# A change to a kernel

A Trainium2 kernel in Tile. Each change is traced through the code before it is run; then its result is given, and at the end why.

## The inputs

From the reference program:

~~~python
D_MODEL = 1024
BATCH = 1
SEQ = 512
DEPTH = 2
HEAD_DIM = 64
ROPE_DIM = HEAD_DIM // 4
ROPE_THETA = 500000.0
Q_BLOCK = 128
NEG_INF = -1e30
RMS_EPS = 1e-6
NSA_HEADS = 4
NSA_CMP_LEN = 32
NSA_CMP_STRIDE = 16
NSA_CMP_HIDDEN = 128
NSA_SEL_LEN = 64
NSA_SEL_TOPK = 16
NSA_WINDOW = 512
NSA_FORCE_SCORE = 1e4
DIL_PATTERNS = ((128, 1), (512, 4), (2048, 16))
DIL_HEADS_PER_GROUP = 2
DIL_HEADS = DIL_HEADS_PER_GROUP * len(DIL_PATTERNS)
FOX_HEADS = 6
D_FF = 2816
NSA_Q_W = NSA_HEADS * HEAD_DIM
NSA_KV_W = 6 * HEAD_DIM
NSA_GATE_W = 3 * NSA_HEADS
DIL_W = DIL_HEADS * HEAD_DIM
DIL_OUT_W = DIL_HEADS_PER_GROUP * HEAD_DIM
FOX_W = FOX_HEADS * HEAD_DIM
IN_WIDTHS = (NSA_Q_W, NSA_KV_W, NSA_GATE_W, 3 * DIL_W, 3 * FOX_W, FOX_HEADS, 3 * D_MODEL)
IN_COLS = sum(IN_WIDTHS)
kernel_name = 'hybrid_nsa_dilated_fox_macaron_block'
_drawn_inputs = setup_inputs
def setup_inputs(seed: int = 0) -> dict:
    key = jax.random.key(seed)
    ks = jax.random.split(key, 17)
    L, D = DEPTH, D_MODEL
    def nrm(k, shape, scale):
        return jax.random.normal(k, shape, jnp.float32) * scale
    return {
        'x': nrm(ks[0], (BATCH, SEQ, D), 1.0),
        'c': nrm(ks[1], (BATCH, D), 1.0),
        'ada_w': nrm(ks[2], (L, D, 9 * D), 0.5 * D ** -0.5),
        'ada_b': nrm(ks[3], (L, 9 * D), 0.02),
        'norm_g': 1.0 + nrm(ks[4], (L, 3, D), 0.05),
        'final_norm_g': 1.0 + nrm(ks[5], (D,), 0.05),
        'ffn_w_in': nrm(ks[6], (L, 2, D, 2 * D_FF), D ** -0.5),
        'ffn_w_out': nrm(ks[7], (L, 2, D_FF, D), D_FF ** -0.5),
        'mix_w_in': nrm(ks[8], (L, D, IN_COLS), D ** -0.5),
        'nsa_cmp_pe': nrm(ks[9], (L, 2, NSA_CMP_LEN, HEAD_DIM), 0.1),
        'nsa_cmp_w1': nrm(ks[10], (L, 2, NSA_CMP_LEN * HEAD_DIM, NSA_CMP_HIDDEN), (NSA_CMP_LEN * HEAD_DIM) ** -0.5),
        'nsa_cmp_w2': nrm(ks[11], (L, 2, NSA_CMP_HIDDEN, HEAD_DIM), NSA_CMP_HIDDEN ** -0.5),
        'fox_f_bias': jax.random.uniform(ks[12], (L, FOX_HEADS), jnp.float32, 1.0, 6.0),
        'br_w_nsa': nrm(ks[13], (L, NSA_Q_W, D), NSA_Q_W ** -0.5),
        'br_w_dil': nrm(ks[14], (L, DIL_OUT_W, D), DIL_OUT_W ** -0.5),
        'br_w_fox': nrm(ks[15], (L, FOX_W, D), FOX_W ** -0.5),
        'mix_w_out': nrm(ks[16], (L, D, D), D ** -0.5),
    }
def setup_inputs(seed=0):
    import zlib
    import numpy as np
    out = dict(_drawn_inputs(seed))
    spreads = {}
    factors = {'ada_b': 2.703, 'norm_g': 3.174, 'nsa_cmp_pe': 8.0}
    for name, (base, spread) in spreads.items():
        noise = np.random.default_rng([zlib.crc32(name.encode()), seed]).standard_normal(out[name].shape)
        drawn = base * np.exp(spread * noise) if base else spread * noise
        out[name] = jnp.asarray(drawn.astype(out[name].dtype))
    for name, factor in factors.items():
        out[name] = (out[name] * factor).astype(out[name].dtype)
    return out
~~~

## The kernel

This version passes the check below. Parts that the changes do not touch are left out, as marked.

~~~python
from contextlib import ExitStack
import numpy as np
import concourse.bass as bass
import concourse.tile as tile
from concourse import mybir
# ... lines 6 to 12 stand in the diff
P = 128
D = 1024
S = 512
L = 2
FF = 2816
NK = D // P
NT = S // P
NF = FF // P
HF = NF // 2
NEG = -1e30
EPS = 1e-6
SCALE = 0.125
# ... lines 25 to 28 left out
def _constants():
# ... lines 30 to 44 left out
    oneh = np.zeros((P, 6))
    oneh[np.arange(6), np.arange(6)] = oneh[32 + np.arange(6), np.arange(6)] = 1.0
# ... lines 47 to 49 left out
    at, off = {}, 0
    for k, v in cols.items():
        at[k] = (off, off + v.shape[1])
# ... lines 53 to 56 left out
SW = 4 * 274
def f32(ap):
    return ap.bitcast(F32)
# ... lines 60 to 80 left out
    br_b,
    br_c,
    mix_out,
    out,
):
    nc = tc.nc
    V, A, G, T = nc.vector, nc.scalar, nc.gpsimd, nc.tensor
# ... lines 88 to 93 stand in the diff
    ps_s = ctx.enter_context(tc.tile_pool(name="ps_s", bufs=2, space=bass.MemoryType.PSUM))
    ps_t = ctx.enter_context(tc.tile_pool(name="ps_t", bufs=2, space=bass.MemoryType.PSUM))
    ps_o = ctx.enter_context(tc.tile_pool(name="ps_o", bufs=2, space=bass.MemoryType.PSUM))
    def g(dt=F32, name="g", tag="g"):
        return gen.tile([P, 512], dt, tag=tag, name=name, bufs=BUFS[tag])
    def st(cols=4, name="st"):
        return small.tile([P, cols], F32, tag=f"st{cols}", name=name, bufs=12)
    def bank(pool, tag):
        return pool.tile([P, 512], F32, tag=tag, name=tag)
    def mm():
        return bank(ps_mm, "mm")
    def ss():
        return bank(ps_s, "s")
    def tt():
        return bank(ps_t, "t")
    now = [0.0]
    def mul(o, w, x, start, stop):
        T.matmul(o, w, x, start=start, stop=stop)
        now[0] += max(256, o.free_size()) / 2400
    def tpose(o, x):
        T.transpose(o, x, ident)
        now[0] += 0.11
    def sub(o, a, b):
        V.tensor_tensor(o, a, b, ALU.subtract)
    def split(hi, lo, src):
        A.copy(hi, src)
        sub(lo, src, f32(hi))
    cst = keep.tile([P, _NCONST], F32, name="cst")
    nc.sync.dma_start(cst, consts)
    def C(name):
# ... lines 124 to 130 stand in the diff
    nc.sync.dma_start(cond, c_row.to_broadcast([P, D]))
    A.activation(cond, cond, AF.Silu)
    ng = keep.tile([P, L * 3 * NK], F32, name="ng")
# ... lines 134 to 141 stand in the diff
        hi = slabs.tile([P, SW], F32R, tag="hi", name="hi", bufs=4)
        lo = slabs.tile([P, SW], F32R, tag="lo", name="lo", bufs=4)
        split(hi[:, :cols], lo[:, :cols], raw[:, :cols])
        return hi, lo
    def wk(slab_, k):
        return slab_[0][:, k * P : k * P + P], slab_[1][:, k * P : k * P + P]
    mods = []
    for l in range(L):
        m = keep.tile([P, 72], F32, name=f"mod{l}")
        b = keep.tile([P, 72], F32, name=f"adab{l}")
        nc.sync.dma_start(b, ada_b[l])
        for j in (1, 4, 7):
            V.tensor_scalar(b[:, j * 8 : j * 8 + 8], b[:, j * 8 : j * 8 + 8], 1.0, None, ALU.add)
        mods.append((m, b))
    def ada(l, j, k):
        m, b = mods[l]
        raw = slabs.tile([P, SW], F32, tag="raw", name="raw", bufs=3)
        nc.sync.dma_start(raw[:, :D], ada_w[l, j, k])
        col = slice(j * 8 + k, j * 8 + k + 1)
        V.scalar_tensor_tensor(raw[:, :D], raw[:, :D], 1.0, cond, ALU.mult, ALU.mult, accum_out=m[:, col])
        if j % 3 == 0:
            V.tensor_tensor(m[:, col], m[:, col], b[:, col], ALU.add)
        elif j % 3 == 1:
            gi = (l * 3 + j // 3) * NK + k
            V.scalar_tensor_tensor(m[:, col], m[:, col], b[:, col], ng[:, gi : gi + 1], ALU.add, ALU.mult)
        else:
            V.tensor_scalar(m[:, col], m[:, col], b[:, col], 0.5, ALU.add, ALU.mult)
    def do(jobs, n=1):
        for _ in range(min(n, len(jobs))):
            ada(*jobs.pop(0))
    def mod(l, j, k):
        return mods[l][0][:, j * 8 + k : j * 8 + k + 1]
    HALVES = (slice(0, 256), slice(256, 512))
    ALL = (slice(0, 512),)
    def square(acc, k, cs):
        if k == 0:
            A.activation(acc[:, cs], h[k][:, cs], AF.Square)
        else:
# ... lines 180 to 187 stand in the diff
        ms = st(4, "ms")
# ... lines 189 to 210 stand in the diff
            mul(ps, wh, xh, i == 0, False)
            mul(ps, wh, xl, False, False)
            mul(ps, wl, xh, False, i == n - 1)
            yield 0
# ... lines 215 to 249 stand in the diff
            def load(f):
                i = f - half * HF
                tag = "st" if i < 7 else "y"
                hid.append((g(F32R, "hh", tag), g(F32R, "hl", tag)))
                do(jobs)
                return slab(w_in[l, s, f, 0]), slab(w_in[l, s, f, 1])
            def act(f, cs, pg, pu):
                hi, lo = hid[f - half * HF]
                v = g(name="v")[:, : cs.stop - cs.start]
                A.activation(v, pg, AF.Silu)
                V.tensor_tensor(v, v, pu, ALU.mult)
# ... lines 261 to 275 stand in the diff
                ps = mm(), mm()
                for o, x in zip(ps, sl):
                    fm(o, parts([wk(x, k) for k in range(NK)], n))
                act(f, ALL[0], *ps)
            def weights(d):
# ... lines 281 to 289 stand in the diff
            wh, wl = (x[:, (k % 4) * ncols : (k % 4 + 1) * ncols] for x in sl[k // 4])
            mul(ps[:, :ncols], xh[:, tok], wh, k == 0, False)
            mul(ps[:, :ncols], xh[:, tok], wl, False, False)
            mul(ps[:, :ncols], xl[:, tok], wh, False, k == NK - 1)
            yield 0
    def tm_slabs(l, ci, ncols):
        return [slab(w_tm[l, ci, i][:, : 4 * ncols], 4 * ncols) for i in range(2)]
    def tm_chunk(nx, l, ci, ncols, evac):
        sl = tm_slabs(l, ci, ncols)
        for t in range(NT):
            ps = mm()
            yield from tm_steps(ps, sl, nx, t, ncols)
            evac(t, ps)
    def tm_tile():
        return gen.tile([P, NT, 4, 64], F32, tag="tm", name="tm", bufs=2)
    def rope(tm, nh):
# ... lines 306 to 321 left out
        ps = bank(ps_t, "t")
# ... lines 323 to 329 left out
    def q_stacks(ps, perm=False):
# ... lines 331 to 340 left out
    def k_pair(ps, perm=False):
        ds = []
        for e in range(2):
            src = vp(ps[64 * e : 64 * e + 64], perm)
            d, k2 = g(F32R, "kd", "st"), g(F32R, "k2", "st")
            for o in range(2):
                rows = slice(64 * o, 64 * o + 64)
# ... lines 348 to 351 left out
    def scores(o, q, qs, k, ks):
        mul(o, q[:, qs], k[0][:, ks], True, False)
        mul(o, q[:, qs], k[1][:, ks], False, True)
    def maxadd(o, s, m, acc, first=None):
        V.tensor_tensor_reduce(o, s, m, 1.0, -3.0e38 if first is None else first, ALU.add, ALU.max, acc)
    def negate(mx):
        nb = st(4, "nb")
        V.tensor_scalar(nb[:, : mx.shape[-1]], mx, -SCALE, None, ALU.mult)
        return nb
    def pv(o, v, ph, pl, start, stop):
        mul(o, v, ph, start, False)
        mul(o, v, pl, False, stop)
    def halves(y, ps, e, vo=lambda x: x, vi=lambda x: x):
        tmp = g(name="tmp")
        n = ps.shape[-1]
        A.copy(tmp[0:64, :n], ps[64:128])
        V.tensor_tensor(vo(y[64 * e : 64 * e + 64]), vi(ps[0:64]), vi(tmp[0:64, :n]), ALU.add)
    def vtile():
        return gen.tile([P, NT, 2, 2, 64], F32R, tag="v", name="v", bufs=4)
    def v_evac(v, t, src):
        split(v[:, t, :, 0, :], v[:, t, :, 1, :], src.rearrange("p (h d) -> p h d", d=64))
    def vs(v, t, hh):
        return v[:, t, hh, :, :]
# ... lines 375 to 383 stand in the diff
                if wait is None:
                    active.remove(step)
                else:
                    step[1] = now[0] + wait
                continue
            if filler is None:
                i = next((i for i, f in enumerate(fillers) if f[0]() <= now[0]), None)
                filler = None if i is None else fillers.pop(i)[1]
            if filler is not None:
# ... lines 393 to 403 stand in the diff
        def after(*names):
            return lambda: max([ready.get(x, 1e9) for x in names], default=0.0)
        def copier(tm):
            def evac(t, ps):
                A.copy(tm[:, t], ps[:, :256].rearrange("p (h d) -> p h d", d=64))
            return evac
        def proj(src, out):
            sl = slab(src)
            ps = mm()
            yield from fm_steps(ps, parts([wk(sl, k) for k in range(NK)], nx))
            out(ps)
        def v_transposed(src, perm):
            pt = tt()
            for t in range(NT):
                tpose(pt[:, t * P : t * P + P], src[:, t * P : t * P + P])
            v = vtile()
# ... lines 420 to 443 stand in the diff
        gf = small.tile([P, NT, 18], F32, tag="gf", name="gf", bufs=2)
        def evac_b(t, ps):
            v_evac(vn, t, ps[:, :128])
            v_evac(vd0, t, ps[:, 128:256])
            A.copy(gf[:, t, :], ps[:, 256:274])
        for _ in tm_chunk(nx, l, 2, 274, evac_b):
            pass
        gate = small.tile([P, NT, 12], F32, tag="gate", name="gate", bufs=2)
        A.activation(gate, gf[:, :, 0:12], AF.Tanh, scale=0.5)
        V.tensor_scalar(gate, gate, 0.5, 0.5, ALU.mult, ALU.add)
        w2 = small.tile([P, 3, 64], F32, tag="w2", name="w2", bufs=1)
        nc.sync.dma_start(w2, cmp_w2[l])
        w2h = small.tile([P, 3, 64], F32R, tag="w2h", name="w2h", bufs=1)
        w2l = small.tile([P, 3, 64], F32R, tag="w2l", name="w2l", bufs=1)
        split(w2h, w2l, w2)
        pe = small.tile([P, 2, 16], F32, tag="pe", name="pe", bufs=2)
# ... lines 460 to 481 left out
        def compress():
# ... lines 483 to 485 left out
            for j in range(2):
                ph = ss()
                for half in range(2):
                    sl = slab(cmp_w1[l, j, half])
# ... lines 490 to 495 left out
                hid = small.tile([P, 32], F32, tag="hid", name="hid", bufs=2)
# ... lines 497 to 526 left out
        qst, kn = [], {}
        def nsa_stacks():
            kn[1] = k_dup(transposed(tmk, 0, dup=True))
            yield 2
            kn[2] = k_dup(transposed(tmk, 1, dup=True))
            qst.extend(q_stacks(transposed(tmq, 0)))
            yield 2
            qst.extend(q_stacks(transposed(tmq, 2)))
            mark("nsa", 2)
# ... lines 536 to 541 left out
        def ot_done(i):
# ... lines 543 to 546 left out
            qs = slice(i * P, (i + 1) * P)
# ... lines 548 to 558 left out
        def nsa_cmp(i):
            qs = slice(i * P, (i + 1) * P)
            ps = ss()
            for hd in range(4):
                scores(ps[:, hd * 32 : hd * 32 + 32], qst[hd], qs, kc, slice(0, 32))
            pc = small.tile([P, 4, 32], F32, tag="pc", name="pc", bufs=2)
            V.tensor_tensor(
                pc,
                ps[:, :128].rearrange("p (h n) -> p h n", n=32),
                C("cmp")[:, i * 32 : i * 32 + 32].unsqueeze(1).to_broadcast([P, 4, 32]),
                ALU.add,
            )
            mx, den = st(4, "mx"), st(4, "den")
            V.tensor_reduce(mx, pc, AX.X, ALU.max)
            V.tensor_tensor(pc, pc, mx.unsqueeze(2).to_broadcast([P, 4, 32]), ALU.subtract)
            A.activation(pc, pc, AF.Exp, scale=SCALE)
            V.tensor_reduce(den, pc, AX.X, ALU.add)
            V.reciprocal(den, den)
            V.tensor_tensor(den, den, gate[:, i, 0:12:3], ALU.mult)
            if i == 0:
                V.tensor_scalar(den, den, C("valid"), None, ALU.mult)
            V.tensor_tensor(pc, pc, den.unsqueeze(2).to_broadcast([P, 4, 32]), ALU.mult)
            yield 5
            pt = tt()
            tpose(pt[:, :P], pc)
            pth, ptl = g(F32R, "pth"), g(F32R, "ptl")
            split(pth[:, :P], ptl[:, :P], pt[:, :P])
            yield 2
            ot, n, first = ot_of(i)
            for hd in range(4):
                cols = slice(hd * P, hd * P + P)
                pv(ot[:, cols], vcm[0][:, hd], pth[:, :P], ptl[:, :P], first, n == 1 and hd == 3)
            ots[i][2] = False
            ot_done(i)
        def nsa_unit(i, br):
            qs = slice(i * P, (i + 1) * P)
            N = (i + 1) * P
            mx = st(4, "mx")
# ... lines 597 to 611 stand in the diff
            normalise(units, den)
            yield 4 + 0.7 * (i + 1)
# ... lines 614 to 620 stand in the diff
            yield from pv_steps(range(i + 1), turn, lambda j, x: nsa_pv(i, br, j, x))
        def nsa_pv(i, br, j, x):
            ot, n, first = ot_of(i)
            pv(ot, vs(vn, j, br - 1), *x, first, n == 1)
# ... lines 625 to 638 stand in the diff
        def dil_proj(gi):
            tmd[gi] = tm_tile()
            yield from tm_chunk(nx, l, 3 + gi, 256, copier(tmd[gi]))
            rope(tmd[gi], 4)
            do(jobs)
            if gi:
                src = g(name="vsrc")
                yield from proj(w_fm[l, gi - 1], lambda ps: A.copy(vw(src, True), vp(ps, True)))
                vd[gi] = v_transposed(src, True)
            mark(f"dp{gi}", 2)
        def dil_stacks(gi):
            q = q_stacks(transposed(tmd[gi], 0), perm=gi > 0)
            dst[gi] = q, k_pair(transposed(tmd[gi], 2), perm=gi > 0)
            og[gi] = [g(name="og"), 2]
            mark(f"ds{gi}", 4)
            yield 0
        def dil_end(gi):
            og[gi][1] -= 1
            if og[gi][1] == 0:
                mark(f"dil{gi}", 2)
        def dil0(e):
            qd, kd = dst[0][0][e], dst[0][1][e]
            mx = st(4, "mx")
# ... lines 662 to 675 stand in the diff
            V.reciprocal(den, den)
            normalise(units, den)
# ... lines 678 to 692 stand in the diff
                       b == 0, b == n - 1)
            yield from pv_steps(range(NT), turn, use)
            halves(og[0][0], ot, e)
            dil_end(0)
        def dil_unit(gi, e):
            if gi == 0:
                yield from dil0(e)
                return
            qd, kd = dst[gi][0][e], dst[gi][1][e]
            ps = ss()
            for r in range(4):
# ... lines 704 to 717 stand in the diff
            normalise(units, den)
            yield 6
            pt = tt()
            for r in range(4):
                tpose(pt[:, r * P : r * P + P], p3[:, r])
            th, tl = g(F32R, "pth"), g(F32R, "ptl")
            split(th, tl, pt)
            yield 1.5
            ot = bank(ps_o, "o")
            for r in range(4):
                rs = slice(r * P, r * P + P)
                pv(ot[:, rs], vs(vd[gi], r, e), th[:, rs], tl[:, rs], True, True)
            halves(og[gi][0], ot, e, vo=lambda x: x.rearrange("p (a r) -> p r a", r=4),
                   vi=lambda x: x.rearrange("p (r a) -> p r a", r=4))
            dil_end(gi)
        yb = []
        def dil_merge():
# ... lines 735 to 744 left out
            for gi in range(3):
                pt = tt()
# ... lines 747 to 771 left out
        cums, vfx, fst, fy = [], {}, {}, {}
        yc = {}
        def fox_v(ci):
# ... lines 775 to 780 left out
            else:
                src = g(name="vsrc")
                yield from proj(w_fm[l, 2], lambda ps: A.copy(src, ps))
                vfx[2] = v_transposed(src, False)
            mark(f"fv{ci}", 2)
        def fox_cum():
            fb = small.tile([6, 1], F32, tag="fb", name="fb", bufs=2)
            nc.sync.dma_start(fb, fox_b[l])
            pf = tt()
            for t in range(NT):
                tpose(pf[0:6, t * P : t * P + P], gf[:, t, 12:18])
            z, e_, cum = g(name="z"), g(name="e"), g(name="cum")
            z, e_, cum = z[0:6], e_[0:6], cum[0:6]
            A.activation(z, pf[0:6], AF.Identity, bias=fb)
            A.activation(e_, z, AF.Abs)
            A.activation(e_, e_, AF.Exp, scale=-1.0)
            A.activation(e_, e_, AF.Ln, bias=1.0)
# ... lines 798 to 804 stand in the diff
            mark("cum", 8)
            yield 0
        def fox_proj(pair):
            box = []
            yield from proj(w_fm[l, 3 + 2 * pair], lambda ps: box.append(q_stacks(ps)))
            yield from proj(w_fm[l, 4 + 2 * pair], lambda ps: box.append(k_pair(ps)))
            fst[pair] = box
            fy[pair] = [g(name="y"), 2]
# ... lines 813 to 844 stand in the diff
            yield 7
            ot = bank(ps_o, "o")
# ... lines 847 to 853 stand in the diff
                return th, tl
            def use(j, x):
                cs = slice(j * P, S)
                pv(ot[:, cs], vs(vfx[pair], j, e), x[0][:, cs], x[1][:, cs], j == 0, j == NT - 1)
            yield from pv_steps(range(NT), turn, use)
            y = fy[pair]
# ... lines 860 to 865 left out
        acc, brs = {}, {}
        def gate_a(d):
            x = g(name="acc", tag="y")
            yield from proj(w_mg[l, 0, d], lambda ps: A.activation(x, ps, AF.Tanh, scale=0.5))
# ... lines 870 to 872 left out
        def branch_a(half):
            sl = slab(br_a[l, half])
# ... lines 875 to 878 left out
        def branch(q, d):
            if q == 1:
                if d == 0:
                    brs[q] = slab(br_b[l])
                ws, ys = [wk(brs[q], d)], [yb]
            else:
                if d % 2 == 0:
                    brs[q] = slab(br_c[l, d // 2], 6 * P)
                ws, ys = [wk(brs[q], (d % 2) * 3 + k) for k in range(3)], [yc[p] for p in range(3)]
            x = g(name="mg")
            yield from proj(w_mg[l, q, d], lambda ps: A.activation(x, ps, AF.Tanh, scale=0.5))
            ps = mm()
            yield from fm_steps(ps, parts(ws, ys))
            V.scalar_tensor_tensor(x, x, 1.0, ps, ALU.add, ALU.mult)
            V.tensor_tensor(acc[d], acc[d], x, ALU.add)
            do(jobs)
            if q == 2:
                tag = "st" if d < 7 else "g"
                hi, lo = g(F32R, "mh", tag), g(F32R, "ml", tag)
                split(hi, lo, acc[d])
# ... lines 899 to 916 stand in the diff
        fillers += [(after("dil0", *nsa_end), fox_v(0))]
        fillers += [(after(*nsa_end, *(f"ga{d}" for d in range(NK))), branch_a(half)) for half in range(2)]
        fillers += [(after("dil1"), fox_proj(0)), (after("dil2"), fox_proj(1))]
# ... lines 920 to 945 stand in the diff
            nc.sync.dma_start(out[k][:, cs], o)
def _tiles(w, width):
    k, n = w.shape
    return w.reshape(k // P, P, n // width, width).transpose(2, 1, 0, 3).reshape(n // width, P, -1)
def _layout(x, c, ada_w, ada_b, norm_g, final_norm_g, ffn_w_in, ffn_w_out, mix_w_in, nsa_cmp_pe,
            nsa_cmp_w1, nsa_cmp_w2, fox_f_bias, br_w_nsa, br_w_dil, br_w_fox, mix_w_out):
    a = {"consts": _CONST}
    a["xT"] = x[0].T.reshape(NK, P, S)
    a["c_row"] = c.reshape(1, D)
    a["ada_w"] = ada_w.transpose(0, 2, 1).reshape(L, 9, NK, P, D)
    a["ada_b"] = ada_b.reshape(L, 72, P).transpose(0, 2, 1)
    a["norm_g"] = norm_g.reshape(L * 3 * NK, P).T
    a["fin_g"] = final_norm_g.reshape(NK, P).T
# ... lines 959 to 966 left out
    dq, dk, dv, fq, fk, fv = 652, 1036, 1420, 1804, 2188, 2572
# ... lines 968 to 998 left out
def kernel(**inputs):
# ... lines 1000 to 1003 left out
    for name, a in arrays.items():
        feed[f"in_{name}_dram"] = a
        args.append(nc.dram_tensor(f"in_{name}_dram", a.shape, mybir.dt.from_np(a.dtype), kind="ExternalInput").ap())
    args.append(nc.dram_tensor("out_0_dram", (NK, P, S), F32, kind="ExternalOutput").ap())
# ... lines 1008 to 1011 left out
~~~

## The check

Each version is built for the chip and then run in the instruction-level simulator with its race detector on. The run must end, and the outputs must be finite and agree with the reference within bounds. A version can fail by a data race, a semaphore race, a deadlock, NaN or inf, wrong values, a read of memory that it has not written, or a refusal by the build. The simulator fills memory that was never written with NaN and refuses most reads of bytes that still belong to an earlier tile. Tile gives a tile its slot at its first write; tiles of one tag take their slots in the order in which the code first writes them, while other ready work may be reordered; a deadlock over slots is found when the kernel is built. The race detector takes semaphore waits and drains, with what follows from them, as order. Queue order serves between TensorE's matmuls and transposes, except in the row-tile case below; on another engine it does not order a compute instruction's write after an earlier compute instruction's read, whatever the distance. It also counts as data races, when nothing orders them, two engines on one PSUM bank and 32-partition quadrant, reads included; two matmuls from different row tiles of one tiling mode into one bank and quadrant; and two Pool instructions in which different Q7 cores both read or both write the same 16 partitions, the cores being counted from each operand's start partition. A wait on an engine's compute instruction covers its earlier compute instructions. Most reads of SBUF or PSUM bytes last written under another tensor's name are refused, padding included.

## Change 1, to the kernel above

~~~diff
--- before.py
+++ after.py
@@ -6,7 +6,7 @@
 from concourse._compat import with_exitstack
 F32 = mybir.dt.float32
 F32R = mybir.dt.float32r
-BUFS = {"g": 14, "st": 14, "y": 14}
+BUFS = {"g": 14, "st": 14, "y": 14, "h": 8}
 AF = mybir.ActivationFunctionType
 ALU = mybir.AluOpType
 AX = mybir.AxisListType
@@ -88,6 +88,7 @@
     ctx.enter_context(tc.manual_schedule(engines={mybir.EngineType.PE}))
     keep = ctx.enter_context(tc.tile_pool(name="keep", bufs=1))
     slabs = ctx.enter_context(tc.tile_pool(name="slabs", bufs=2))
+    dram = ctx.enter_context(tc.tile_pool(name="dram", bufs=1, space=bass.MemoryType.DRAM))
     gen = ctx.enter_context(tc.tile_pool(name="gen", bufs=1))
     small = ctx.enter_context(tc.tile_pool(name="small", bufs=1))
     ps_mm = ctx.enter_context(tc.tile_pool(name="ps_mm", bufs=2, space=bass.MemoryType.PSUM))
@@ -124,7 +125,7 @@
         a, b = _AT[name]
         return cst[:, a:b]
     ident = C("ident")
-    h = [keep.tile([P, S], F32, name=f"h{k}") for k in range(NK)]
+    h = [g(name="h", tag="h") for _ in range(NK)]
     for k in range(NK):
         nc.sync.dma_start(h[k], xT[k])
     cond = keep.tile([P, D], F32, name="cond")
@@ -134,8 +135,8 @@
     nc.sync.dma_start(ng, norm_g)
     fg = keep.tile([P, NK], F32, name="fg")
     nc.sync.dma_start(fg, fin_g)
-    oneh = keep.tile([38, 6], F32R, name="oneh")
-    A.copy(oneh, C("oneh")[0:38])
+    oneh = keep.tile([P, 6], F32R, name="oneh")
+    A.copy(oneh, C("oneh"))
     def slab(src, cols=8 * P):
         raw = slabs.tile([P, SW], F32, tag="raw", name="raw", bufs=3)
         nc.sync.dma_start(raw[:, :cols], src)
@@ -180,8 +181,8 @@
             sq = g(name="sq")
             A.activation(sq[:, cs], h[k][:, cs], AF.Square)
             V.tensor_tensor(acc[:, cs], acc[:, cs], sq[:, cs], ALU.add)
-    def rstd_rows(acc, hf):
-        ps = bank(ps_s, "s")
+    def stat(acc, hf):
+        ps = ss()
         for t in range(2):
             c0 = (2 * hf + t) * P
             T.matmul(ps[:, t : t + 1], acc[:, c0 : c0 + P], C("ones"), start=True, stop=True)
@@ -189,22 +190,39 @@
         V.tensor_scalar(ms[:, :2], ps[:, :2], 1.0 / D, EPS, ALU.mult, ALU.add)
         rs = st(4, "rs")
         G.tensor_tensor(rs[:, :2], ms[:, :2], C("mhalf")[:, :2], ALU.pow)
-        pr = bank(ps_t, "t")
-        for t in range(2):
-            T.transpose(pr[:, t * P : (t + 1) * P], rs[:, t : t + 1].to_broadcast([P, P]), ident)
-        return pr[:, :256]
-    def norm(l, j, acc):
-        nh = [gen.tile([P, S], F32R, tag="nh", name="nh", bufs=NK) for _ in range(NK)]
-        nl = [gen.tile([P, S], F32R, tag="nl", name="nl", bufs=NK) for _ in range(NK)]
-        for hf, cs in enumerate(HALVES):
-            pr = rstd_rows(acc, hf)
+        return rs
+    def rows(rs):
+        pr = tt()
+        for i, x in enumerate(rs):
+            for t in range(2):
+                c0 = (2 * i + t) * P
+                T.transpose(pr[:, c0 : c0 + P], x[:, t : t + 1].to_broadcast([P, P]), ident)
+        return pr[:, : 256 * len(rs)]
+    def norm_tiles():
+        return [
+            (gen.tile([P, S], F32R, tag="nh", name="nh", bufs=NK), gen.tile([P, S], F32R, tag="nl", name="nl", bufs=NK))
+            for _ in range(NK)
+        ]
+    def norm(l, j, n, pr, cs, k):
+        u = g(name="u")[:, : cs.stop - cs.start]
+        V.scalar_tensor_tensor(u, h[k][:, cs], mod(l, 3 * j + 1, k), pr, ALU.mult, ALU.mult)
+        b = mod(l, 3 * j, k)
+        hi, lo = n[k]
+        A.activation(hi[:, cs], u, AF.Identity, bias=b)
+        V.scalar_tensor_tensor(lo[:, cs], u, b, f32(hi[:, cs]), ALU.add, ALU.subtract)
+    def norm_first(l, j, nrm, run):
+        acc, pr = nrm
+        n = norm_tiles()
+        for k in range(NK):
+            norm(l, j, n, pr, HALVES[0], k)
+        rs = []
+        def second():
+            pr = rows(rs)
             for k in range(NK):
-                u = g(name="u")[:, :256]
-                V.scalar_tensor_tensor(u, h[k][:, cs], mod(l, 3 * j + 1, k), pr, ALU.mult, ALU.mult)
-                b = mod(l, 3 * j, k)
-                A.activation(nh[k][:, cs], u, AF.Identity, bias=b)
-                V.scalar_tensor_tensor(nl[k][:, cs], u, b, f32(nh[k][:, cs]), ALU.add, ALU.subtract)
-        return nh, nl
+                norm(l, j, n, pr, HALVES[1], k)
+        run(n, 0, {1: lambda: rs.append(stat(acc, 1)), 4: second})
+        run(n, 1, {})
+        return n
     def fm_steps(ps, parts):
         n = len(parts)
         for i, (wh, wl, xh, xl) in enumerate(parts):
@@ -215,35 +233,40 @@
     def fm(ps, parts):
         for _ in fm_steps(ps, parts):
             pass
-    def side_by_side(gens):
+    def side_by_side(gens, hooks={}):
         gens = list(gens)
+        k = 0
         while gens:
             gens = [x for x in gens if next(x, None) is not None]
+            if k in hooks:
+                hooks[k]()
+            k += 1
     def parts(ws, xs, cs=ALL[0]):
         return [(*w, x[0][:, cs], x[1][:, cs]) for w, x in zip(ws, xs)]
     def residual(l, j, weights, xs, last, jobs):
         acc = g(name="acc", tag="y") if last else None
-        ds = list(range(NK))
-        for cs, d in [(ALL[0], d) for d in ds[:-2]] + [(cs, d) for cs in HALVES for d in ds[-2:]]:
-            if cs.start == 0:
-                ws = weights(d)
-                if d == NK - 2:
-                    held = {}
-                if d >= NK - 2:
-                    held[d] = ws
-            else:
-                ws = held[d]
+        todo = [(ALL[0], d) for d in range(NK - 2)] + [(cs, d) for cs in HALVES for d in range(NK - 2, NK)]
+        held = {}
+        pr = None
+        for i, (cs, d) in enumerate(todo):
+            if d not in held:
+                held[d] = weights(d)
             ps = mm()
             o = ps[:, : cs.stop - cs.start]
-            fm(o, parts(ws, xs, cs))
+            final = last and i == len(todo) - 1
+            if final:
+                rs = stat(acc, 0)
+            for k, _ in enumerate(fm_steps(o, parts(held[d], xs, cs))):
+                if final and k == len(xs) - 3:
+                    pr = rows([rs])
             V.scalar_tensor_tensor(h[d][:, cs], o, mod(l, 3 * j + 2, d), h[d][:, cs], ALU.mult, ALU.add)
             if last:
                 square(acc, d, cs)
             do(jobs)
-        return acc
-    def ffn(l, s, acc, jobs, first=False):
+        return acc, pr
+    def ffn(l, s, nrm, jobs, first=False):
         j = 0 if s == 0 else 2
-        n = list(zip(*norm(l, j, acc)))
+        n = None
         for half in range(2):
             hid = []
             fs = list(range(half * HF, half * HF + HF))
@@ -261,15 +284,25 @@
                 split(hi[:, cs], lo[:, cs], v)
             if half == 0:
                 sl = [load(f) for f in (0, 1)]
-                for cs in ALL if first else HALVES:
-                    w = cs.stop - cs.start
-                    ps = [x[:, :w] for x in (mm(), mm(), ss(), ss())]
+                def run(n, hf, hooks):
+                    cs = ALL[0] if hf is None else HALVES[hf]
+                    ps = [x[:, : cs.stop - cs.start] for x in (mm(), mm(), ss(), ss())]
                     side_by_side(
-                        fm_steps(o, parts([wk(x, k) for k in range(NK)], n, cs))
-                        for o, x in zip(ps, (*sl[0], *sl[1]))
+                        (fm_steps(o, parts([wk(x, k) for k in range(NK)], n, cs)) for o, x in zip(ps, (*sl[0], *sl[1]))),
+                        hooks,
                     )
                     act(0, cs, ps[0], ps[1])
                     act(1, cs, ps[2], ps[3])
+                if first:
+                    n = norm_tiles()
+                    pr = rows([stat(nrm[0], hf) for hf in range(2)])
+                    for k in range(NK):
+                        ada(l, 1, k)
+                        ada(l, 0, k)
+                        norm(l, j, n, pr, ALL[0], k)
+                    run(n, None, {})
+                else:
+                    n = norm_first(l, j, nrm, run)
                 fs = fs[2:]
             for f in fs:
                 sl = load(f)
@@ -281,9 +314,9 @@
                 a = slab(w_out[l, s, half, d, :, : 6 * P], 6 * P)
                 b = slab(w_out[l, s, half, d, :, 6 * P :], 5 * P)
                 return [wk(a, k) for k in range(6)] + [wk(b, k) for k in range(5)]
-            acc = residual(l, j, weights, hid, half == 1, jobs)
+            nrm = residual(l, j, weights, hid, half == 1, jobs)
         do(jobs, len(jobs))
-        return acc
+        return nrm
     def tm_steps(ps, sl, nx, t, ncols):
         tok = slice(t * P, (t + 1) * P)
         for k, (xh, xl) in enumerate(nx):
@@ -375,9 +408,11 @@
     def interleave(mains, fillers, width):
         mains, fillers = list(mains), list(fillers)
         active, filler = [], None
+        def fits(need):
+            return len(active) < width and all(sum(a[2][i] for a in active) + need[i] <= 8 for i in range(2))
         while mains or active or fillers or filler:
-            while mains and len(active) < width and mains[0][0]() <= now[0]:
-                active.append([mains.pop(0)[1], now[0]])
+            while mains and mains[0][0]() <= now[0] and fits(mains[0][2]):
+                active.append([mains[0][1], now[0], mains.pop(0)[2]])
             step = next((a for a in active if a[1] <= now[0]), None)
             if step:
                 wait = next(step[0], None)
@@ -393,11 +428,10 @@
                 if next(filler, None) is None:
                     filler = None
                 continue
-            now[0] = min([a[1] for a in active] + [f[0]() for f in mains[:1] + fillers])
+            times = [a[1] for a in active] + [f[0]() for f in mains[:1] + fillers]
+            now[0] = min(x for x in times if x > now[0])
             assert now[0] < 1e9
-    def mixing(l, acc_sq, jobs):
-        nh, nl = norm(l, 1, acc_sq)
-        nx = list(zip(nh, nl))
+    def mixing(l, nrm, jobs):
         ready = {}
         def mark(name, lag):
             ready[name] = now[0] + lag
@@ -420,24 +454,30 @@
             for t in range(NT):
                 v_evac(v, t, pt[:, t * P : t * P + P])
             return v
-        def softmax_rows(units, mx, bias_of=None):
+        def softmax_rows(units, mx):
             den = st(4, "den")
             nb = negate(mx)
-            for i, (p_, w) in enumerate(units):
-                A.activation(p_[:, :w], p_[:, :w], AF.Exp, bias=nb[:, i : i + 1], scale=SCALE,
-                             accum_out=den[:, i : i + 1])
+            for i, x in enumerate(units):
+                A.activation(x, x, AF.Exp, bias=nb[:, i : i + 1], scale=SCALE, accum_out=den[:, i : i + 1])
             return den
         def normalise(units, r):
-            for i, (p_, w) in enumerate(units):
-                G.tensor_scalar(p_[:, :w], p_[:, :w], r[:, i : i + 1], 1.0, ALU.mult, ALU.mult)
+            for i, x in enumerate(units):
+                G.tensor_scalar(x, x, r[:, i : i + 1], 1.0, ALU.mult, ALU.mult)
+        def ptile():
+            return g(name="p", tag="h")
         tmq, tmk = tm_tile(), tm_tile()
         sl = [tm_slabs(l, 0, 256), tm_slabs(l, 1, 256)]
-        for ts in ((0, 1), (2, 3)):
+        def run(n, hf, hooks):
             ps = [mm(), mm(), ss(), ss()]
-            jobs4 = [(c, t) for t in ts for c in range(2)]
-            side_by_side(tm_steps(o, sl[c], nx, t, 256) for o, (c, t) in zip(ps, jobs4))
-            for o, (c, t) in zip(ps, jobs4):
+            which = [(c, t) for t in (2 * hf, 2 * hf + 1) for c in range(2)]
+            side_by_side((tm_steps(o, sl[c], n, t, 256) for o, (c, t) in zip(ps, which)), hooks)
+            for o, (c, t) in zip(ps, which):
                 copier((tmq, tmk)[c])(t, o)
+        nx = norm_first(l, 1, nrm, run)
+        away = []
+        for k in range(NK):
+            away.append(dram.tile([P, S], F32, tag=f"h{k}", name=f"h{k}"))
+            nc.sync.dma_start(away[k], h[k])
         rope(tmk, 3)
         rope(tmq, 4)
         vn, vd0 = vtile(), vtile()
@@ -597,15 +637,14 @@
             units = []
             per = 512 // N
             for hd in range(4):
+                c = slice((hd % per) * N, (hd % per) * N + N)
                 if hd % per == 0:
                     if hd >= 2 * per:
-                        yield 0.6
-                    ps = ss()
-                o = ps[:, (hd % per) * N : (hd % per) * N + N]
-                scores(o, qst[hd], qs, kn[br], slice(0, N))
-                p_ = g(name="p")
-                maxadd(p_[:, :N], o, C("causal")[:, S - N : S], mx[:, hd : hd + 1])
-                units.append((p_, N))
+                        yield 1.0
+                    ps, p_ = ss(), ptile()
+                scores(ps[:, c], qst[hd], qs, kn[br], slice(0, N))
+                maxadd(p_[:, c], ps[:, c], C("causal")[:, S - N : S], mx[:, hd : hd + 1])
+                units.append(p_[:, c])
             den = softmax_rows(units, mx)
             V.reciprocal(den, den)
             V.tensor_tensor(den, den, gate[:, i, br:12:3], ALU.mult)
@@ -614,7 +653,7 @@
             def turn(j):
                 pt = tt()
                 for hd in range(4):
-                    tpose(pt[:, hd * P : hd * P + P], units[hd][0][:, j * P : j * P + P])
+                    tpose(pt[:, hd * P : hd * P + P], units[hd][:, j * P : j * P + P])
                 th, tl = g(F32R, "pth"), g(F32R, "ptl")
                 split(th, tl, pt)
                 return th, tl
@@ -625,14 +664,11 @@
             ots[i][2] = False
             ot_done(i)
         def pv_steps(js, turn, use):
-            held = []
             for j in js:
-                held.append((j, turn(j)))
-                if len(held) == 2:
-                    yield 1.0
-                    use(*held.pop(0))
-            yield 1.5
-            use(*held.pop(0))
+                x = turn(j)
+                yield 1.5
+                use(j, x)
+                yield 0
         lse = small.tile([P, 3, NT, 2], F32, tag="lse", name="lse", bufs=1)
         den_all = small.tile([P, 3, NT, 2], F32, tag="dena", name="dena", bufs=1)
         og, vd, tmd, dst = {}, {0: vd0}, {}, {}
@@ -662,14 +698,13 @@
             units = []
             for i in range(NT):
                 if i % 2 == 0:
-                    ps = ss()
+                    ps, p_ = ss(), ptile()
                 lo = max(0, i - 1)
                 N = (i + 1 - lo) * P
-                o = ps[:, (i % 2) * 256 : (i % 2) * 256 + N]
-                scores(o, qd, slice(i * P, (i + 1) * P), kd, slice(lo * P, (i + 1) * P))
-                p_ = g(name="p")
-                maxadd(p_[:, :N], o, C("dil0")[:, 256 - N : 256], mx[:, i : i + 1])
-                units.append((p_, N))
+                c = slice((i % 2) * 256, (i % 2) * 256 + N)
+                scores(ps[:, c], qd, slice(i * P, (i + 1) * P), kd, slice(lo * P, (i + 1) * P))
+                maxadd(p_[:, c], ps[:, c], C("dil0")[:, 256 - N : 256], mx[:, i : i + 1])
+                units.append(p_[:, c])
             V.tensor_scalar(lse[:, 0, :, e], mx, SCALE, None, ALU.mult)
             den = softmax_rows(units, mx)
             V.tensor_copy(den_all[:, 0, :, e], den)
@@ -678,15 +713,15 @@
             yield 6
             ot = bank(ps_o, "o")
             def turn(i):
-                n = units[i][1] // P
+                n = min(2, i + 1)
                 pt = tt()
                 for b in range(n):
-                    tpose(pt[:, b * P : b * P + P], units[i][0][:, b * P : b * P + P])
+                    tpose(pt[:, b * P : b * P + P], units[i][:, b * P : b * P + P])
                 th, tl = g(F32R, "pth"), g(F32R, "ptl")
                 split(th[:, : n * P], tl[:, : n * P], pt[:, : n * P])
                 return th, tl
             def use(i, x):
-                n = units[i][1] // P
+                n = min(2, i + 1)
                 for b in range(n):
                     cs = slice(b * P, b * P + P)
                     pv(ot[:, i * P : (i + 1) * P], vs(vd[0], max(0, i - 1) + b, e), x[0][:, cs], x[1][:, cs],
@@ -704,14 +739,14 @@
                 rs = slice(r * P, r * P + P)
                 scores(ps[:, rs], qd, rs, kd, rs)
             mask = C("causal")[:, 384:512] if gi == 1 else C("dil2")
-            p_ = g(name="p")
+            p_ = ptile()
             p3 = p_.rearrange("p (r a) -> p r a", r=4)
             V.tensor_tensor(p3, ps.rearrange("p (r a) -> p r a", r=4),
                             mask.unsqueeze(1).to_broadcast([P, 4, P]), ALU.add)
             mx = st(4, "mx")
             V.tensor_reduce(mx, p3, AX.X, ALU.max)
             V.tensor_scalar(lse[:, gi, :, e], mx, SCALE, None, ALU.mult)
-            units = [(p3[:, r], P) for r in range(4)]
+            units = [p3[:, r] for r in range(4)]
             den = softmax_rows(units, mx)
             V.tensor_copy(den_all[:, gi, :, e], den)
             V.reciprocal(den, den)
@@ -798,7 +833,7 @@
             V.scalar_tensor_tensor(z, z, 0.0, e_, ALU.min, ALU.subtract)
             V.tensor_tensor_scan(cum, C("ones")[0:6].to_broadcast([6, S]), z, 0.0, ALU.mult, ALU.add)
             V.tensor_scalar(cum, cum, -1.0 / SCALE, None, ALU.mult)
-            both = small.tile([38, S], F32R, tag="cum", name="cum", bufs=1)
+            both = small.tile([P, S], F32R, tag="cum", name="cum", bufs=1)
             V.memset(f32(both), 0.0)
             split(both[0:6], both[32:38], cum)
             cums.append(both)
@@ -813,32 +848,22 @@
             mark(f"fp{pair}", 5)
         def fox_unit(pair, e):
             hd = 2 * pair + e
-            pb = tt()
-            oh = oneh[:, hd : hd + 1].to_broadcast([38, P])
-            mul(pb, oh, cums[0], True, True)
-            ckb, ckm = g(name="ckb"), g(name="ckm")
-            A.copy(ckb, pb)
-            G.tensor_tensor(ckm.rearrange("p (i a) -> p i a", a=P), ckb.rearrange("p (i a) -> p i a", a=P),
-                            C("causal")[:, 384:512].unsqueeze(1).to_broadcast([P, 4, P]), ALU.add)
-            yield 2
+            oh = oneh[:, hd : hd + 1].to_broadcast([P, P])
             qd, kd = fst[pair][0][e], fst[pair][1][e]
-            mx, m1 = st(4, "mx"), st(4, "m1")
-            units = []
-            for i in range(NT):
-                if i != 1:
-                    if i == 3:
-                        yield 0.7
-                    ps = ss()
+            mx = st(4, "mx")
+            units = [None] * NT
+            for i, c0 in ((0, 0), (2, P), (3, 0), (1, 0)):
+                if c0 == 0:
+                    if i == 1:
+                        yield 1.5
+                    ps, p_ = ss(), ptile()
                 N = (i + 1) * P
-                dg = slice(i * P, N)
-                c0 = P if i == 1 else 0
-                scores(ps[:, c0 : c0 + N], qd, dg, kd, slice(0, N))
-                p_ = g(name="p")
-                if i:
-                    maxadd(p_[:, : i * P], ps[:, c0 : c0 + i * P], ckb[:, : i * P], m1[:, i : i + 1])
-                maxadd(p_[:, dg], ps[:, c0 + i * P : c0 + N], ckm[:, dg], mx[:, i : i + 1],
-                       m1[:, i : i + 1] if i else None)
-                units.append((p_, N))
+                c = slice(c0, c0 + N)
+                mul(ps[:, c], oh, cums[0][:, :N], True, False)
+                mul(ps[:, c], qd[:, i * P : N], kd[0][:, :N], False, False)
+                mul(ps[:, c], qd[:, i * P : N], kd[1][:, :N], False, True)
+                maxadd(p_[:, c], ps[:, c], C("causal")[:, S - N : S], mx[:, i : i + 1])
+                units[i] = p_[:, c]
             den = softmax_rows(units, mx)
             V.reciprocal(den, den)
             normalise(units, den)
@@ -847,7 +872,7 @@
             def turn(j):
                 pt = tt()
                 for i in range(j, NT):
-                    tpose(pt[:, i * P : i * P + P], units[i][0][:, j * P : j * P + P])
+                    tpose(pt[:, i * P : i * P + P], units[i][:, j * P : j * P + P])
                 cs = slice(j * P, S)
                 th, tl = g(F32R, "pth"), g(F32R, "ptl")
                 split(th[:, cs], tl[:, cs], pt[:, cs])
@@ -899,18 +924,20 @@
                 mg.append((hi, lo))
         mg = []
         now_ = after()
-        mains = [(now_, nsa_stacks()), (now_, compress())]
+        mains = [(now_, nsa_stacks(), (0, 2)), (now_, compress(), (0, 6))]
         for i in range(NT):
-            mains += [(after("nsa"), nsa_unit(i, 1)), (after("nsa"), nsa_unit(i, 2)), (after("cmp"), nsa_cmp(i))]
+            need = ((1, 2, 4, 4)[i], 3)
+            mains += [(after("nsa"), nsa_unit(i, 1), need), (after("nsa"), nsa_unit(i, 2), need)]
+            mains += [(after("cmp"), nsa_cmp(i), (0, 3))]
         nsa_end = tuple(f"ya{i}" for i in range(NT))
         for gi in range(3):
-            mains += [(after(f"ds{gi}"), dil_unit(gi, e)) for e in range(2)]
+            mains += [(after(f"ds{gi}"), dil_unit(gi, e), (2 if gi == 0 else 1, 3)) for e in range(2)]
             if gi < 2:
-                mains.insert(len(mains) - 1, (after(f"dp{gi + 1}"), dil_stacks(gi + 1)))
-        mains.append((after("dil0", "dil1", "dil2"), dil_merge()))
-        mains.append((now_, fox_cum()))
+                mains.insert(len(mains) - 1, (after(f"dp{gi + 1}"), dil_stacks(gi + 1), (0, 0)))
+        mains.append((after("dil0", "dil1", "dil2"), dil_merge(), (0, 5)))
+        mains.append((now_, fox_cum(), (0, 3)))
         for p in range(3):
-            mains += [(after("cum", f"fp{p}", f"fv{p // 2}"), fox_unit(p, e)) for e in range(2)]
+            mains += [(after("cum", f"fp{p}", f"fv{p // 2}"), fox_unit(p, e), (3, 3)) for e in range(2)]
         fillers = [(after("nsa"), dil_proj(0)), (after("dp0"), dil_stacks(0)), (after("nsa"), dil_proj(1))]
         fillers += [(after("ds0"), dil_proj(2))]
         fillers += [(now_, gate_a(d)) for d in range(NK)]
@@ -920,26 +947,27 @@
         fillers += [(after("yb"), branch(1, d)) for d in range(NK)]
         fillers += [(after("yc0"), fox_v(1)), (after("yc0"), fox_proj(2))]
         fillers += [(after("yc0", "yc1", "yc2"), branch(2, d)) for d in range(NK)]
-        interleave(mains, fillers, 2)
+        interleave(mains, fillers, 3)
         do(jobs, len(jobs))
         def weights(d):
             sl = slab(mix_out[l, d])
             return [wk(sl, k) for k in range(NK)]
+        for k in range(NK):
+            h[k] = g(name="h", tag="h")
+            nc.sync.dma_start(h[k], away[k])
         return residual(l, 1, weights, mg, True, jobs)
     acc = g(name="acc", tag="y")
     for k in range(NK):
         square(acc, k, ALL[0])
-    for k in range(NK):
-        ada(0, 1, k)
-        ada(0, 0, k)
     def tiles(l, js):
         return [(l, j, k) for j in js for k in range(NK)]
+    nrm = acc, None
     for l in range(L):
-        acc = ffn(l, 0, acc, tiles(0, (2, 3, 4, 5)) if l == 0 else tiles(1, (4, 5)), first=l == 0)
-        acc = mixing(l, acc, tiles(l, (6, 7, 8)))
-        acc = ffn(l, 1, acc, tiles(1, (0, 1, 2, 3)) if l == 0 else [])
+        nrm = ffn(l, 0, nrm, tiles(0, (2, 3, 4, 5)) if l == 0 else tiles(1, (4, 5)), first=l == 0)
+        nrm = mixing(l, nrm, tiles(l, (6, 7, 8)))
+        nrm = ffn(l, 1, nrm, tiles(1, (0, 1, 2, 3)) if l == 0 else [])
     for hf, cs in enumerate(HALVES):
-        pr = rstd_rows(acc, hf)
+        pr = rows([stat(nrm[0], 1)]) if hf else nrm[1]
         for k in range(NK):
             o = g(name="fin")[:, :256]
             V.scalar_tensor_tensor(o, h[k][:, cs], fg[:, k : k + 1], pr, ALU.mult, ALU.mult)
~~~

### Trace

1. Hunks in order.
   - `BUFS` gains "h": 8 slots of [128, 512] fp32. A DRAM pool `dram` is added. `h` moves from eight `keep` tiles to tag "h".
   - `oneh` grows from 38 rows to 128.
   - `rstd_rows` splits into `stat` (one PSUM tile from `ss()`) and `rows` (one from `tt()`). `norm` becomes per-chunk, and `norm_first` runs it with hooks.
   - `side_by_side` takes hooks by round. `residual` emits `stat` and `rows` for half 0 inside its last group. `ffn` wraps its first pair in `run`.
   - `interleave` gains `fits` over two needs, and its width becomes 3. `softmax_rows` and `normalise` take slices. `ptile` uses tag "h".
   - `mixing` projects through `run`, copies `h` to DRAM and reloads it before the residual.
   - The nsa, dil0, dil and fox units pack several score blocks into one p tile. `pv_steps` loses its lookahead.
   - `both` becomes [128, S]. Fox puts its bias in by a matmul. Mains get needs, and the driver passes `nrm`.

2. Space. Eight `keep` tiles of 2 KiB per partition leave and eight tag-"h" slots of 2 KiB arrive. `oneh` and `both` keep their bytes per partition. SBUF growth is nil. The PSUM pools ps_s, ps_t and ps_o have `bufs=2` each, and ps_mm keeps its `bufs=2`: eight banks, all taken.

3. `oneh` and `both`. `A.copy(oneh, C("oneh"))` reads the 128-row constant, whose rows outside 0-5 and 32-37 are zero. `V.memset(f32(both), 0.0)` covers 128 rows before the split. The fox bias matmul therefore sums hi and lo times one, plus zeros, over written bytes.

4. Fox units. Order (0, 0), (2, P), (3, 0), (1, 0): i=0 takes columns 0:128, i=2 takes 128:512 of the same bank, i=3 takes 0:512 of the next, i=1 takes 0:256 of a third after `yield 1.5`. Does i=2's `start=True` spoil i=0? The Trainium skill's PSUM page says the first matmul of a group clears bits over the bank, not data; i=0's group has ended by then, so its values stay. The mask `C("causal")[:, S - N : S]` is the slice nsa uses for the same N. All four `mx` columns are written before `negate`.

5. Packed p tiles. nsa uses 1, 2, 4, 4 tiles for i = 0 to 3, dil0 two, the other dil units one, fox three; the first entries of the needs agree. In dil0, i=0 writes only 0:128 of its half, and `n = min(2, i + 1)` gives one block, so no unwritten column is read.

6. Tag "h" slots between `h` and p. `nc.sync.dma_start(away[k], h[k])` is written after `norm_first` and before any `ptile()`, so the eight `h` tiles have their last reader ahead. The reload at the end comes after every unit has issued its transposes. The sums of needs stay at or below 8. This reuse closes.

7. `interleave`. Could `min(x for x in times if x > now[0])` be empty? With nothing runnable, every active entry lies past `now[0]`; if none is active, the head of mains fits, so its time lies ahead, or a filler's does. Could width 3 put three units on the two "o" banks? Units that use "o" carry 3 in the second need, and 3+3+3 = 9 exceeds 8, so only a stacks job joins two of them. `dil_merge` has lines left out; with need 5 it runs beside one unit at most.

8. `residual`'s tail. In the last group, `ps = mm()`, then `rs = stat(acc, 0)` takes one "s" bank. `V.tensor_scalar(ms...)` reads it at once and frees it, needing no later matmul. `rows([rs])` comes at round `len(xs) - 3`: round 5 of 8 in the mixer, 8 of 11 in the ffn. `acc` half 0 is complete, since both HALVES[0] chunks of d = 6 and 7 precede. The "t" bank it leaves lives until the HALVES[0] norms read it.

9. `norm_first` and its hooks. The call is `run(n, 0, {1: lambda: rs.append(stat(acc, 1)), 4: second})`. In `mixing`, `run` begins `ps = [mm(), mm(), ss(), ss()]`; in `ffn` it is `(mm(), mm(), ss(), ss())`. Round 0 of `side_by_side` writes the first step of all four, so both "s" slots are taken. Round 1 adds k = 1. Then `hooks[1]()` calls `stat(acc, 1)`, whose first line is `ps = ss()`, a third tile of tag "s" with `bufs=2`. Its first write is `T.matmul(ps[:, t : t + 1], acc[:, c0 : c0 + P], C("ones"), ...)`. Where does its slot come from?

10. The two holders are the accumulating banks. Each still has rounds 2 to 7 to receive, and its reader comes only after the loop: `copier((tmq, tmk)[c])(t, o)` in the mixer, `act(1, cs, ps[2], ps[3])` in the ffn. (In the ffn the "s" banks are the pu and pg of f = 1, per the order `*sl[0], *sl[1]`.) So neither slot is released before round 7's matmuls finish.

11. Could the tensor engine run rounds 2 to 7 ahead of the stat matmul? `tc.manual_schedule(engines={mybir.EngineType.PE})` puts exactly that engine under the code's own order, and the stat matmul is written before round 2. The Trainium skill's TensorE page says matmuls start and complete in program order; only weight loads are pulled ahead. So the stat matmul waits for a bank whose release needs matmuls queued behind it: a cycle.

12. Could an earlier "s" tile leave room? Only two slots exist and both are live. `residual`'s `stat(acc, 0)` tile is already freed, so it neither helps nor harms. `second` at round 4 takes a `tt()` bank; there the other users await only reads that need no later matmul, so that one would not block. The old code called `rstd_rows` before the `mm(), mm(), ss(), ss()` group, so no third "s" tile met two open ones.

13. When is it met? The first ffn has `first=True` and calls `run(n, None, {})` with its stats taken beforehand, so it is clean. The first `norm_first` is in `mixing(0, ...)`. It is met on every schedule that keeps the written PE order, and Tile finds slot deadlocks at build, before the simulator could reach any value.

14. Weighing: the h/p reuse, the fox bias and the interleave needs trace clean on the printed lines. The third "s" tile inside the open four-bank group is a certain circular wait. Forecast: the build should report a deadlock over the slots of tag "s" in ps_s.

Verdict before the run: it deadlocks (chance of passing: 6 in 100).

### Result

The version deadlocked.

~~~text
DeadlockException: Deadlock detected!
Tile cum_15711 (needed by I-15712, InstMemset from kernel.py::837) is waiting for a slot of tag 'cum' (without tag= or offset=, a tile's tag is its name) of pool 'small' (bufs=1); all of that tag's slots are held by cum_5466.
Tile w2h_13592 (needed by I-13594, InstTensorCopy from kernel.py::120) is waiting for a slot of tag 'w2h' (without tag= or offset=, a tile's tag is its name) of pool 'small' (bufs=1); all of that tag's slots are held by w2h_3347.
Tile hi_3212 (needed by I-3214, InstTensorCopy from kernel.py::120) is waiting for a slot of tag 'hi' (without tag= or offset=, a tile's tag is its name) of pool 'slabs' (bufs=4); all of that tag's slots are held by hi_2857, hi_2863, hi_2869, hi_2875.
Tile raw_3467 (needed by I-3468, InstDMACopy from kernel.py::142) is waiting for a slot of tag 'raw' (without tag= or offset=, a tile's tag is its name) of pool 'slabs' (bufs=3); all of that tag's slots are held by raw_3210, raw_3216, raw_3402.
Tile s_2955 (needed by I-2956, InstMatmult from kernel.py::188) is waiting for a slot of tag 's' (without tag= or offset=, a tile's tag is its name) of pool 'ps_s' (bufs=2); all of that tag's slots are held by s_2929, s_2930.
If the tiles on a line above must be live at the same time, raise bufs= for their tag or give some of them another tag.
  line 1036, in kernel: with tile.TileContext(nc) as tc:
~~~

## Trying a fix

Steps 9 to 11 found it: s_2955, needed by the matmul I-2956 at line 188 in `stat`, waits in `ps_s` (bufs=2) on s_2929 and s_2930, the open accumulators. A repair needs a bank that no open group holds; `ps_o` is idle at every `stat` call.

~~~diff
--- before.py
+++ after.py
@@ -183,5 +183,5 @@
             V.tensor_tensor(acc[:, cs], acc[:, cs], sq[:, cs], ALU.add)
     def stat(acc, hf):
-        ps = ss()
+        ps = bank(ps_o, "o")
         for t in range(2):
             c0 = (2 * hf + t) * P
~~~

Every `stat` call lies outside `interleave`, so both "o" banks are free or await only reads that need no later matmul. The early statistic keeps its place at round 1, and PSUM stays at eight banks. The other message lines look like queues behind the stuck matmul. The risk is a fault hidden until now: the packed units, the three-wide interleave with its slot needs, or the DRAM copy of `h`. These traced clean on the printed lines. Chance of passing: 77 in 100.

The patched version passed the check.

The build ended without the deadlock, and the simulator run passed; the patched version was not run on a chip. The patch cures the fault for the check: the statistic stays at round 1, so the overlap that the change sought is kept, and nothing of it is given up. The reading of the other lines as queues fits the pass, but no run tested any hunk alone. That no other open group holds an "o" bank at a `stat` call rests partly on left-out lines, such as those of `ot_of`; the pass agrees with it.

## Why change 1 failed

The rule comes from the code and the message: on an engine kept in written order, no instruction may wait, directly or through other work, for a slot whose release depends on work written after it on that engine. Before the change, `norm` was written in full, with its `rstd_rows` calls and their "s" tiles, before the four-bank groups that read its output. The first `norm_first` is in `mixing(0, ...)`, the likely place.

On a chip. The build stops while the instructions are being ordered, so no program exists and nothing reaches a chip.

The trace in hindsight. The forecast was right. Step 9 decided it, by counting a third "s" tile while two were open; steps 10 and 11 closed the cycle.

Recounted: 2+2+2+2 = 8 PSUM banks; rounds 2 to 7 remain of 8; p tiles 1, 2, 4, 4 for nsa and three for fox; 3+3+3 = 9 > 8.

Step 7 rested on left-out lines for `dil_merge`, as it said, and also for `compress` and `ot_of`. The patched version keeps the "h" reuse, the fox bias matmul and the needs in `interleave`, and it passed with them together, so none of them fails this check.

To carry over. When a helper that takes a PSUM tile is moved into the middle of an open group of accumulating matmuls, count the tiles of its tag that the group holds against `bufs`. On an engine kept in written order, check whether the holders' release needs matmuls written after the helper.
